# A change to a kernel

A Trainium2 kernel in raw Bass. Each change is traced through the code before it is run; then its result is given, and at the end why.

## The inputs

From the reference program:

~~~python
D_MODEL = 2048
BATCH = 1
SEQ = 256
DEPTH = 1
DEC_BATCH = 8
DEC_SEQ = 4
PAST_LEN = 2048
PAGE_SIZE = 128
D_MIX = D_MODEL
D_ATTN = D_MIX // 2
D_SSM = D_MIX - D_ATTN
HEAD_DIM = 64
N_HEADS = D_ATTN // HEAD_DIM
N_KV_HEADS = N_HEADS // 4
REP = N_HEADS // N_KV_HEADS
D_KV = N_KV_HEADS * HEAD_DIM
ROT_DIM = HEAD_DIM // 4
ROPE_THETA = 500000.0
WINDOW = 128
Q_BLOCK = 128
SSM_CH = 16
N_SSM_GROUPS = D_SSM // SSM_CH
SSM_STATE = 64
PROJ_COLS = D_ATTN + 2 * D_KV + D_SSM
N_EXPERT_GROUPS = 4
EXPERTS_PER_GROUP = 8
N_EXPERTS = N_EXPERT_GROUPS * EXPERTS_PER_GROUP
D_EXPERT = D_MODEL // 4
TOP_K_IN_GROUP = 2
DEEPNORM_ALPHA = (2.0 * DEPTH) ** 0.25
DEEPNORM_BETA = (8.0 * DEPTH) ** -0.25
LN_EPS = 1e-5
kernel_name = 'hymba_s5_swa_sink_hiermoe_deepnorm_adaln_step'
~~~

The reference program's inputs, by name, type and shape:

~~~text
x_prompt: float32 [1, 256, 2048]
x_sample: float32 [8, 4, 2048]
cache_k_win: float32 [1, 8, 128, 4, 64]
cache_v_win: float32 [1, 8, 128, 4, 64]
state_ssm_re: float32 [1, 8, 64, 64]
state_ssm_im: float32 [1, 8, 64, 64]
c_prompt: float32 [1, 2048]
c_sample: float32 [8, 2048]
ada_w: float32 [1, 2048, 12288]
ada_b: float32 [1, 12288]
w_in: float32 [1, 2048, 2560]
attn_sinks: float32 [1, 16]
ssm_lambda_re: float32 [1, 64, 64]
ssm_lambda_im: float32 [1, 64, 64]
ssm_log_step: float32 [1, 64]
ssm_b_re: float32 [1, 64, 64, 16]
ssm_b_im: float32 [1, 64, 64, 16]
ssm_c_re: float32 [1, 64, 16, 64]
ssm_c_im: float32 [1, 64, 16, 64]
ssm_d: float32 [1, 1024]
ssm_glu_w: float32 [1, 1024, 1024]
ssm_glu_b: float32 [1, 1024]
attn_norm_g: float32 [1, 1024]
ssm_norm_g: float32 [1, 1024]
w_out: float32 [1, 2048, 2048]
ln1_g: float32 [1, 2048]
ln1_b: float32 [1, 2048]
router_group_w: float32 [1, 2048, 4]
router_group_b: float32 [1, 4]
router_expert_w: float32 [1, 2048, 32]
router_expert_b: float32 [1, 32]
exp_w_gate: float32 [1, 32, 2048, 512]
exp_w_up: float32 [1, 32, 2048, 512]
exp_w_down: float32 [1, 32, 512, 2048]
ln2_g: float32 [1, 2048]
ln2_b: float32 [1, 2048]
~~~

## The kernel

This version passes the check below. Parts that the changes do not touch are left out, as marked.

~~~python
from contextlib import ExitStack
import numpy as np
import concourse.bass as bass
from concourse import mybir
F32 = mybir.dt.float32
I32 = mybir.dt.int32
ALU = mybir.AluOpType
ACT = mybir.ActivationFunctionType
AX = mybir.AxisListType
P = 128
D = 2048
KD = D // P
SEQ, NB, DS = 256, 8, 4
NS = NB * DS
T = SEQ + NS
# ... lines 16 to 20 left out
G, CH, ST = 64, 16, 64
NP = G // 2
# ... lines 23 to 36 left out
QC = 4
NC = T // QC
NSC = NS // QC
# ... lines 40 to 45 left out
C_ID, C_ONE, C_IOTA, C_ROT, C_SEL, C_N = 0, 128, 256, 320, 368, 528
# ... lines 47 to 114 left out
SHARED = {
    "last_ps": ("ct_ps", 1),
    "zt_ps": ("co_ps", 1),
    "z_logits": ("state_ps", 1),
# ... lines 119 to 140 left out
    "sct_ready": ("ssmx_free", 8),
    "lgs_ready": ("sum4_ready", 1),
    "zl_ready": ("ab_ready", 16),
    "h2a_ps": ("xt_ps", 12),
    "xf_ps": ("gx_ps", 5),
    "dr_ready": ("gx_ready", 5),
    "h2a_ready": ("sp_ready", 9),
    "y_all": ("rms_ready", 1),
    "lg_read": ("scale2_one", 1),
# ... lines 150 to 156 stand in the diff
def spread(ap, n):
    return ap.unsqueeze(len(ap.shape)).to_broadcast(list(ap.shape) + [n])
def spread_mid(ap, n):
    return ap.unsqueeze(1).to_broadcast([ap.shape[0], n, ap.shape[1]])
def build(nc, a, o, scratch):
    plan = chunk_plan()
    first = {}
    for n, c in enumerate(plan):
# ... lines 165 to 171 left out
    with ExitStack() as ctx:
# ... lines 173 to 175 left out
        X = sb("X", [P, 3, D])
        H = sb("H", [P, 3, D])
        MT = sb("MT", [P, KD, T])
        MOD = sb("MOD", [P, 4, 512])
        GE = sb("GE", [P, 2, D])
        BC = sb("BC", [P, 4, 8, P])
# ... lines 182 to 185 left out
        HF = sb("HF", [P, 2, NP])
# ... lines 187 to 192 left out
        sden = sb("sden", [P, NB])
# ... lines 194 to 198 left out
        bank = ctx.enter_context(nc.psum_tensor("bank", [P, 8, 512], F32))
        ident = con[:, C_ID:C_ID + P]
        ones = con[:, C_ONE:C_ONE + P]
        later = ring[:, 6:12, :].rearrange("p a b -> p (a b)")
        Hf = H[:, :, :].rearrange("p a b -> p (a b)")
        Xf = X[:, :, :].rearrange("p a b -> p (a b)")
        MODf = MOD[:, :, :].rearrange("p a b -> p (a b)")
        GEf = GE[:, :, :].rearrange("p a b -> p (a b)")
        BCf = BC[:, :, :, :].rearrange("p a b c -> p (a b c)")
        co = Hf[:, 3616:3616 + 7 * NP].rearrange("p (i q) -> p i q", i=7)
        H0 = Hf[:, 3104:3616].rearrange("p (c b q) -> p c b q", c=2, b=NB)
        tab = later[:, 8192:12288].rearrange("p (c q t) -> p c q t", c=2, q=NP)
        KC = BCf[:, 0:2048].rearrange("p (b d) -> p b d", b=NB)
        VC = BCf[:, 2048:4096].rearrange("p (b d) -> p b d", b=NB)
        kcT = later[:, 10240:12288].rearrange("p (b g w) -> p b g w", b=NB, g=2)
        UT = Hf[:, 3840:6144].rearrange("p (m r j) -> p m r j", m=8, r=QC)
        qkv = Xf[:, 0:3 * QKV].rearrange("p (b n) -> p b n", b=3)
        Pb = [Xf[:, 4608:5632].rearrange("p (h w) -> p h w", h=4), BCf[:, 2560:3584].rearrange("p (h w) -> p h w", h=4)]
        QS = Xf[:, 5632:6144].rearrange("p (b g r) -> p b g r", b=NB, g=2)
        crow = GEf[0:NROW, 0:2048]
        mod01 = Hf[:, 3840:4864].rearrange("p (v n) -> p v n", v=2)
        abT = Hf[:, 6048:6080].rearrange("p (k v q) -> p k v q", k=4, v=2)
        sum9 = Hf[:, 3072:3104]
        modT = Hf[:, 4864:5152].rearrange("p (v k r) -> p v k r", v=2, k=KD)
        QT = GEf[:, 0:8 * T].rearrange("p (i t) -> p i t", i=8)
# ... lines 224 to 230 stand in the diff
        def S(name):
            name = SHARED[name][0] if name in SHARED else name
            if name not in sems:
                sems[name] = ctx.enter_context(nc.semaphore(name))
            return sems[name]
# ... lines 236 to 240 left out
            def tick(self, ins):
                self.n += 1
                ins.then_inc(self.s, 1)
            def settle(self, eng):
                eng.wait_ge(self.s, self.n)
        dve_chain, pool_chain = Chain(S("dve_self")), Chain(S("pool_self"))
# ... lines 247 to 250 left out
        def load_chunks(sp, begin, end):
            for n in range(begin, min(end, len(plan))):
# ... lines 253 to 259 left out
                elif kind == "adaq":
# ... lines 261 to 263 left out
                elif kind == "qkv":
                    dst, src = dst.rearrange("p (k n) -> p k n", k=4), win[k][:, :, 512 * v:512 * v + 512]
                elif kind == "glu":
# ... lines 267 to 301 left out
        def ln_scale(dst, src, b, n):
            return nc.vector.tensor_scalar(dst[0:n, b, :], src[0:n, b, :], st[0:n, b, 24:25], st[0:n, b, 28:29],
                                           ALU.subtract, ALU.mult)
        def load_expert_chunk(sp, e, j, live=None):
# ... lines 306 to 308 left out
            else:
                w = a["exp_w_down"][0].rearrange("e (p j) d -> e p (j d)", j=4)
                src = w[bass.ds(e, 1), :, D * (j - 8):D * (j - 8) + D]
# ... lines 312 to 319 stand in the diff
        pw = Hf[:, 5152:5408].rearrange("p (c k q) -> p c k q", c=2, k=QC)
        Gk = Hf[:, 5408:5664].rearrange("p (c k q) -> p c k q", c=2, k=QC)
        tq = Hf[:, 5664:6048].rearrange("p (i k q) -> p i k q", i=4, k=3)
        lam = later[0:NP, 10240:10496].rearrange("p (c n) -> p c n", c=2)
        lstep = later[0:NP, 10496:10498]
        dt2 = later[0:NP, 10498:10500]
        cw = later[0:NP, 8192:10240].rearrange("p (i n) -> p i n", i=16)
        srow = later[:, 10752:11264].rearrange("p (j c n) -> p j c n", j=2, c=2)
        vrow = later[0:32, 11264:11392]
        abrow = later[0:8, 11392:11904]
# ... lines 330 to 335 stand in the diff
        wide = MODf.rearrange("p (i n) -> p i n", i=2)
# ... lines 337 to 343 stand in the diff
        XAs = later[:, 4096:4608]
        GX, GXs = later[:, 6144:8192], later[:, 8192:8704]
        Ps = Hf[:, 0:1280].rearrange("p (b w) -> p b w", b=NB)
        PTc = Hf[:, 1280:2304].rearrange("p (b r) -> p b r", b=NB)
        PTn = Xf[0:NS, 4608:5632].rearrange("p (b r) -> p b r", b=NB)
        tmp = BCf[:, 0:1024].rearrange("p (i n) -> p i n", i=2)
        SP = BCf[:, 1024:1536]
        rs_row = Hf[0:1, 2704:2704 + SEQ + P]
        sq_out = BCf[:, 1536:1792]
        sum4 = BCf[:, 1792:1792 + NS]
        OS = BCf[:, 3584:4096].rearrange("p (b d) -> p b d", b=NB)
        att = qkv[:, :, 0:DA]
        UNITS = [(n, g) for n in range(2) for g in range(NKV)]
        X_BANK, Y_BANK = 3, 7
# ... lines 358 to 360 left out
        L = later
        g_q, b_q = L[:, 8704:9216], L[:, 9216:9728]
        dot, sq_junk, w_s = L[:, 9728:10752].rearrange("p (i n) -> p i n", i=2), L[:, 10752:11264], L[:, 11264:11776]
        R4 = BCf[:, 2048:2560]
        R4T = BCf[:, 1824:1888].rearrange("p (k r) -> p k r", k=KD)
        RW4 = BCf[0:4, 1888:1924]
        rw = BCf[:, 2560:2560 + 576].rearrange("p (k e) -> p k e", k=KD)
        rwg = BCf[:, 3136:3200].rearrange("p (k e) -> p k e", k=KD)
        rwe = BCf[:, 3200:3712].rearrange("p (k e) -> p k e", k=KD)
        rbias = BCf[:, 3712:3748]
        rc = BCf[:, 3748:3748 + R_LTS]
        Q4 = BCf[:, 3968:4096]
        LTS = MODf[:, 32:160]
        RT = Hf[:, 4608:4608 + 960].rearrange("p (i b e) -> p i b e", i=10, b=3)
        SC = Hf[:, 5568:5824].rearrange("p (b q r) -> p b q r", b=2, q=4)
        SCT = Hf[:, 5824:6080].rearrange("p (b t) -> p b t", b=2)
        zero72 = Hf[0:1, 5824:5896]
        SUM = Hf[:, 6080:6128].rearrange("p (b i q) -> p b i q", b=2, i=6)
        sm = Hf[:, 6128:6144]
        Ss, Shs = Xf[:, 4608:5120], Xf[:, 5120:5632]
        LG = Xf[:, 5632:5740].rearrange("p (b e) -> p b e", b=3)
        RK = Xf[:, 5740:5868].rearrange("p (b e) -> p b e", b=4)
        rsm = Xf[:, 5868:5964].rearrange("p (i b c) -> p i b c", i=8, b=3)
        xt = Xf[:, 5964:6092].rearrange("p (i e) -> p i e", i=4)
        xf = Xf[:, 6092:6092 + NBLK]
        xk = Hf[:, 4704:4704 + 160].rearrange("p (e k) -> p e k", k=5)
        kc = MODf[:, 0:16]
# ... lines 388 to 463 left out
        def moe_dve(dve, rows_done, go, count, xe, end_of, first_of, behind, both, product, lg, gm, m1, m2):
            V = nc.vector
            def select(it):
# ... lines 467 to 475 left out
                V.tensor_scalar(slot_f[:, :, :], slot_f[:, :, :], float(SLOTS), None, ALU.subtract)\
                 .then_inc(S("sel_ready"), 1)
                dve.wait_ge(S("sel_ready"), it + 1)
# ... lines 479 to 560 left out
            V.tensor_tensor(rsm[:, 1, :, :], lg, gm.to_broadcast([P, 3, NEG]), ALU.subtract).then_inc(S("lg_sub"), 1)
            V.tensor_tensor(m2, m2, m1, ALU.subtract).then_inc(S("lg_sub"), 1)
# ... lines 563 to 569 left out
            for b in range(3):
                for i in range(2):
                    V.tensor_scalar(DW[:, b, i, :], ident, cwt[:, b, i:i + 1], None, ALU.mult).then_inc(S("dw_ready"), 1)
# ... lines 573 to 582 left out
        def moe_act(act):
            def rows_out(it):
                act.wait_ge(S("ga_ps"), it + 1)
                nc.scalar.copy(XG[:, 0, :], bank[:, 0, :]).then_inc(S("rows_ready"), 1)
            def turned_out(it):
                act.wait_ge(S("turn_ps"), it + 1)
                nc.scalar.copy(xT[:, 0, :, :], bank[:, 0, :].rearrange("p (k s) -> p k s", k=4)).then_inc(S("xg_ready"), 1)
            def body(e):
# ... lines 591 to 594 left out
                nc.scalar.copy(aT, bank[:, 3, 0:256].rearrange("p (j s) -> p j s", j=4)).then_inc(S("at_ready"), 1)
# ... lines 596 to 598 left out
                nc.scalar.copy(YS[:, 0, :], bank[:, 4, :]).then_inc(S("ys_act"), 1)
# ... lines 600 to 612 left out
        def moe_pe(pe):
            def gather_first(it):
                pe.wait_ge(S("sel_ready"), it + 1)
# ... lines 616 to 641 left out
            def body(e):
                place = pe.value_load(rint[0:1, bass.ds(e + I_PLACE, 1)], min_val=0, max_val=E - 1)
                pe.wait_ge(S("xg_ready"), 2 * e + 2)
                for k in range(KD):
                    if k == 4:
                        pe.wait_ge(S("sel_ready"), e + 2)
# ... lines 648 to 750 left out
        def tail_act(act):
            for i in range(5):
                act.wait_ge(S("g2_ps"), i + 1)
                dst = G2[:, 512 * i:512 * i + 512] if i < 4 else G2s
                nc.scalar.copy(dst, bank[:, (6, 7, 2, 3, 6)[i], :]).then_inc(S("g2_ready"), 1)
# ... lines 756 to 769 left out
        def tail_dve(dve):
# ... lines 771 to 783 left out
            def moments(b):
# ... lines 785 to 789 left out
                V.scalar_tensor_tensor(out=m[:, 3:4], in0=m[:, 1:2], scalar=EPS, in1=m[:, 2:3],
                                       op0=ALU.add, op1=ALU.subtract).then_inc(S("ln_var"), 1)
            def norm(b):
# ... lines 793 to 795 left out
                for h in range(2):
                    c = slice(h * D // 2, (h + 1) * D // 2)
                    x = X[:, b, c]
                    go(V.scalar_tensor_tensor(out=x, in0=x, scalar=m[:, 0:1], in1=GE[:, 0, c], op0=ALU.subtract, op1=ALU.mult))
# ... lines 800 to 808 left out
            V.scalar_tensor_tensor(out=mq[:, 26:27], in0=mq[:, 25:26], scalar=EPS, in1=mq[:, 23:24],
                                   op0=ALU.add, op1=ALU.subtract).then_inc(S("ln_var"), 1)
# ... lines 811 to 815 left out
            go(V.scalar_tensor_tensor(out=xq, in0=xq, scalar=mq[:, 24:25], in1=g2_q, op0=ALU.subtract, op1=ALU.mult))
# ... lines 817 to 821 left out
        with nc.Block() as block:
            @block.sync
            def _(sp):
# ... lines 825 to 837 left out
                        sp.wait_ge(S("smp_sq"), since("smp_sq") + 2)
                    load_expert_chunk(sp, 0, j)
                for j in range(PRE_RING, RING):
# ... lines 841 to 850 stand in the diff
                    pool.dma_start(lam[:, i, :], a[s][0].rearrange("(q h) n -> q (h n)", h=2)).then_inc(S("lam_in"), 16)
                pool.dma_start(lstep, a["ssm_log_step"][0].rearrange("(q h) -> q h", h=2)).then_inc(S("lam_in"), 16)
                for i, s in enumerate(("attn_norm_g", "ssm_norm_g", "ssm_glu_b", "ssm_d")):
# ... lines 854 to 856 left out
                pool_chain.tick(nc.gpsimd.memset(Cw[:, :, :, :], 0.0))
                pool_chain.settle(pool)
# ... lines 859 to 867 left out
                                           a[s][0].rearrange("(m q h) c n -> q h c m n", q=4, h=2)[q, h])\
                                .then_inc(S("c_in"), 16)
# ... lines 870 to 881 stand in the diff
                for g in range(NKV):
                    pool.dma_start(sinkc[32 * g:32 * g + 16, :],
                                   a["attn_sinks"][0, 4 * g:4 * g + 4].unsqueeze(1).to_broadcast([4, 4]).unsqueeze(2))\
                        .then_inc(S("sink_in"), 16)
                for i in range(2):
                    nc.gpsimd.memset(h_buf[:, i, :, :, NSC:NSC + 1], 0.0).then_inc(S("h0_ready"), 1)
                for m in range(8):
                    if m >= 2:
                        pool.wait_ge(S("y_out"), m - 1)
                    nc.gpsimd.tensor_copy(h_buf[:, m % 2, :, :, 0:NSC],
                                          H0[:, :, :, 4 * m:4 * m + 4].rearrange("p c b q -> p c q b"))\
                      .then_inc(S("h0_ready"), 1)
                pool.wait_ge(S("ssmx_ps"), 32)
# ... lines 895 to 911 left out
                for i, s in ((0, "k"), (1, "v")):
                    cache = (KC, VC)[i]
                    new = slice(DA + DKV * i, DA + DKV * i + DKV)
# ... lines 915 to 918 left out
                    for b in range(NB):
                        pool.dma_start(dst[WIN - DS:WIN, b, :], qkv[DS * b:DS * b + DS, 2, new]).then_inc(S("kv_out"), 16)
                pool.wait_ge(S("q_part_used"), 3)
                pool_chain.tick(nc.gpsimd.memset(QS[:, :, :, :], 0.0))
                pool_chain.settle(pool)
                pool.wait_ge(S("turned"), TURNS)
                for g in range(2):
                    for r in range(REP):
                        nc.gpsimd.tensor_copy(QS[:, :, g, 4 * r:4 * r + 4],
                                              QT[:, 4 * g + r, SEQ:T].rearrange("p (b t) -> p b t", b=NB))\
# ... lines 929 to 940 left out
                pool_chain.tick(nc.gpsimd.memset(R4, 0.0))
                pool_chain.settle(pool)
                for r, x in enumerate(("ln1_g", "ln1_b")):
# ... lines 944 to 950 left out
                pool.dma_start(GEf[:, 0:D], a["ln1_g"].to_broadcast([P, D])).then_inc(S("ln1_in"), 16)
                pool.dma_start(GEf[:, D:2 * D], a["ln1_b"].to_broadcast([P, D])).then_inc(S("ln1_in"), 16)
# ... lines 953 to 966 left out
            def _(act):
# ... lines 968 to 983 left out
                for i in range(12):
                    b, n = BLK[i // 4]
                    act.wait_ge(S("xt_ps"), i + 1)
                    nc.scalar.copy(MT[:, 4 * (i % 4):4 * (i % 4) + 4, P * b:P * b + n],
                                   bank[:, i % 4, 0:4 * n].rearrange("p (k t) -> p k t", k=4))\
                      .then_inc(S("xt_ready"), 1)
                def mod_in(j, v):
                    act.wait_ge(used, first[("adaq", j, 4 * v + 3)] + 1)
                    if j:
                        act.wait_ge(S("modt_ps"), j)
                    nc.scalar.copy(mod01[:, v, :].rearrange("p (k x) -> p k x", k=4),
# ... lines 995 to 1002 stand in the diff
                for i in range(4):
                    act.wait_ge(S("bct_ps"), i + 1)
                    c = i // 2
                    nc.scalar.mul(CT[:, c, 16 * (i % 2):16 * (i % 2) + 16, :],
                                  bank[:, i, :].rearrange("p (q n) -> p q n", q=16), -1.0 if c else 1.0)\
# ... lines 1008 to 1029 stand in the diff
                    if x:
                        act.wait_ge(S("q_part_used"), x)
                    for i in range(6):
# ... lines 1033 to 1038 left out
                            src = src.rearrange("p (g r d) -> p g r d", r=REP, g=2)
                        nc.scalar.copy(dst, src).then_inc(S("qkv_free"), 1)
                def turned(t, dst, src):
# ... lines 1042 to 1047 stand in the diff
                for b, n in BLK:
                    t = TURNS_KT + b
                    turned(t, KT[:, :, P * b:P * b + n],
# ... lines 1051 to 1060 left out
                nc.scalar.activation(Z[:, :, 0:SEQ].rearrange("p m (j r) -> p m r j", r=QC), UT[:, :, :, NSC:NC],
                                     ACT.Gelu_apprx_tanh).then_inc(S("z_ready"), 1)
                nc.scalar.activation(Z[:, :, SEQ:T].rearrange("p m (j r) -> p m r j", r=QC), UT[:, :, :, 0:NSC],
# ... lines 1064 to 1069 left out
                def glu_gate(m):
# ... lines 1071 to 1075 left out
                    nc.scalar.activation(gate[:, m, :], bank[:, 4 + m % 2, 0:T], ACT.Sigmoid, bias=vT[:, 16 + m:17 + m])\
# ... lines 1077 to 1086 left out
                for b in range(NB):
# ... lines 1088 to 1092 left out
                for i in range(4):
                    act.wait_ge(S("spt_ps"), i + 1)
                    dst = (PTc if i < 2 else PTn)[:, 4 * (i % 2):4 * (i % 2) + 4, :]
                    nc.scalar.copy(dst, bank[0:dst.shape[0], i, :].rearrange("p (b r) -> p b r", b=4))\
                      .then_inc(S("spt_ready"), 1)
                def parts_out(q):
# ... lines 1099 to 1104 left out
                    nc.scalar.copy(SP, bank[:, OUT_BANKS[q][2], :]).then_inc(S("parts_ready"), 1)
# ... lines 1106 to 1163 left out
                def copied(n, dst, src):
                    act.wait_ge(S("r4_ps"), n)
                    nc.scalar.copy(dst, src).then_inc(S("r4_out"), 1)
# ... lines 1167 to 1225 left out
            def _(dve):
# ... lines 1227 to 1272 left out
                dve_chain.tick(V.tensor_scalar(cw[:, A1, :], cw[:, AR, :], 1.0, None, ALU.subtract))
# ... lines 1274 to 1282 left out
                op(CI, T3, T1, ALU.subtract)
# ... lines 1284 to 1294 left out
                V.tensor_copy(co[:, :, :], bank[:, 7, 0:7 * NP].rearrange("p (i q) -> p i q", i=7))\
# ... lines 1296 to 1306 left out
                tt(pw[:, 0, 1, :], t0, t1, ALU.subtract), tt(pw[:, 1, 1, :], t2, t2, ALU.add)
                dve_chain.settle(dve)
                def power(dst, lo, hi, xr, xi):
# ... lines 1310 to 1315 left out
                    tt(dst[:, 0, lo:hi, :], w[0], w[1], ALU.subtract), tt(dst[:, 1, lo:hi, :], w[2], w[3], ALU.add)
# ... lines 1317 to 1320 left out
                for i in range(2):
                    cs, sn, mg = co[:, COS, :], co[:, SIN, :], co[:, MAG, :]
                    tt(t0, cs, cs, ALU.mult), tt(t1, sn, sn, ALU.mult), tt(t2, cs, sn, ALU.mult)
                    tt(mg, mg, mg, ALU.mult)
# ... lines 1325 to 1334 stand in the diff
                    for j, (g, x) in enumerate(((gr, 0), (gi, 1), (gr, 1), (gi, 0))):
                        tt(tmpB[:, j, :, :], g, Braw[:, x, :, :], ALU.mult)
# ... lines 1337 to 1345 stand in the diff
                    src = bank[:, 7, 0:8 * NROW].rearrange("p (v k r) -> p v k r", v=2, k=4)
                    dve.wait_ge(S("modt_ps"), j + 1)
                    dve_chain.tick(V.tensor_tensor(modT[:, 0, ks, :], src[:, 0, :, :], spread(abT[:, :, 0, j], NROW), ALU.add))
                    V.scalar_tensor_tensor(out=modT[:, 1, ks, :], in0=src[:, 1, :, :], scalar=1.0,
                                           in1=spread(abT[:, :, 1, j], NROW), op0=ALU.add, op1=ALU.add)\
                     .then_inc(S("modt_out"), 1)
                    dve.wait_ge(S("modt_out"), j + 1)
                    dve_chain.settle(dve)
                    smp = MT[:, ks, SEQ:T].rearrange("p k (b t) -> p k b t", b=NB)
                    dve_chain.tick(V.tensor_tensor(smp, smp, spread(modT[:, 1, ks, 1:NROW], DS), ALU.mult))
                    for k in range(4 * j, 4 * j + 4):
                        V.tensor_scalar(MT[:, k, 0:SEQ], MT[:, k, 0:SEQ], modT[:, 1, k, 0:1], modT[:, 0, k, 0:1],
# ... lines 1358 to 1371 stand in the diff
                        dve_chain.tick(i)
                    dve_chain.settle(dve)
                def ca_part(i, k):
                    a_r, a_i = spread(pw[:, 0, k, :], 2 * CH), spread(pw[:, 1, k, :], 2 * CH)
                    w = [wide[:, i, :].rearrange("p (q n) -> p q n", q=NP) for i in range(2)]
                    dr, di = CA[:, k, 0, :, :], CA[:, k, 1, :, :]
                    tt(dr, CT[:, 0, :, :], a_r, ALU.mult), tt(w[0], CT[:, 1, :, :], a_i, ALU.mult)
                    tt(di, CT[:, 1, :, :], a_r, ALU.mult), tt(w[1], CT[:, 0, :, :], a_i, ALU.mult)
                    dve_chain.settle(dve)
                    tt(dr, dr, w[0], ALU.add)
                    V.tensor_tensor(di, di, w[1], ALU.subtract).then_inc(S("ca_ready"), 1)
                    dve.wait_ge(S("ca_ready"), i + 1)
                    dve_chain.settle(dve)
# ... lines 1385 to 1391 left out
                while n < NPC:
                    pc, ps = spread(c[:, :, n - 1], n), spread(s[:, :, n - 1], n)
                    lo, hi = slice(0, n), slice(n, 2 * n)
                    w = [wide[:, i, 0:NP * n].rearrange("p (q n) -> p q n", q=NP) for i in range(2)]
# ... lines 1396 to 1398 left out
                    tt(c[:, :, hi], w[0], c[:, :, hi], ALU.subtract)
                    tt(s[:, :, hi], w[1], s[:, :, hi], ALU.add)
# ... lines 1401 to 1407 stand in the diff
                tt(w[2], H0[:, 1, :, :], a4r, ALU.mult), tt(w[3], H0[:, 0, :, :], a4i, ALU.mult)
                dve_chain.settle(dve)
# ... lines 1410 to 1421 stand in the diff
                    x = bank[:, X_BANK:X_BANK + 2, 0:4 * NC].rearrange("p h (l c j) -> p c h l j", l=2, c=2)
                    xr, xi = x[:, 0, :, :, NSC:NC], x[:, 1, :, :, NSC:NC]
                    def pairs(y):
                        return y.rearrange("p (h l) t -> p h l t", h=2)
                    dve.wait_ge(S("ssmx_ps"), 4 * m + 4)
# ... lines 1427 to 1429 left out
                    tt(hs[:, 0, :, :, :], hs[:, 0, :, :, :], x[:, 0, :, :, 0:NSC], ALU.add)
                    V.tensor_tensor(hs[:, 1, :, :, :], hs[:, 1, :, :, :], x[:, 1, :, :, 0:NSC], ALU.add)\
                     .then_inc(S("ssmx_free"), 1)
                    dve_chain.settle(dve)
                    tt(R[:, 0, :, :], R[:, 0, :, :], R[:, 1, :, :], ALU.add)
                    tt(R[:, 2, :, :], R[:, 2, :, :], R[:, 3, :, :], ALU.subtract)
# ... lines 1436 to 1449 left out
                    V.tensor_tensor(hb[:, 0, :, NSC + 1:], R[:, 0, :, :], R[:, 1, :, :], ALU.subtract)\
                     .then_inc(S("h_ready"), 1)
                    V.tensor_tensor(hb[:, 1, :, NSC + 1:], R[:, 2, :, :], R[:, 3, :, :], ALU.add).then_inc(S("h_ready"), 1)
                    dve.wait_ge(S("h_ready"), 2 * m + 2)
                    dve_chain.tick(V.tensor_copy(HF[:, :, q4], hb[:, :, :, NC]))
                def finish(m):
                    dve.wait_ge(S("y_out"), m + 1)
                    u = UT[:, m, :, :].rearrange("p r j -> p (r j)")
                    V.scalar_tensor_tensor(out=u, in0=u, scalar=vT[:, 24 + m:25 + m], in1=bank[:, Y_BANK, 0:T],
# ... lines 1459 to 1469 left out
                def rope(x):
                    lo, nh = ((DA, 4), (0, 8), (512, 8))[x]
                    dve.wait_ge(S("q_part_used"), x + 1)
                    for b, n in BLK:
# ... lines 1474 to 1481 left out
                        V.tensor_tensor(x1, w[0], w[1], ALU.subtract).then_inc(S("rope_ready"), 1)
# ... lines 1483 to 1539 left out
                V.tensor_tensor(sum4, sum4, ident[:, 96:128], ALU.add).then_inc(S("sum4_ready"), 1)
# ... lines 1541 to 1696 left out
                def moments(at, n, x):
# ... lines 1698 to 1700 left out
                    V.scalar_tensor_tensor(out=sm[:, at + 3:at + 4], in0=sm[:, at + 1:at + 2], scalar=EPS,
                                           in1=sm[:, at + 2:at + 3], op0=ALU.add, op1=ALU.subtract).then_inc(S("ms_ready"), 1)
# ... lines 1703 to 1726 left out
                stt(stf[:, 62:64], e_z2, EPS, v2(0), ALU.add, ALU.subtract).then_inc(S("ms_ready"), 1)
# ... lines 1728 to 1806 left out
                go(V.tensor_tensor(first_of, end_of, xe, ALU.subtract))
# ... lines 1808 to 1815 left out
            def _(pe):
                pe.wait_ge(S("con_in"), 16)
                pe.wait_ge(S("silu_c"), 1)
                for k in range(KD):
                    mm = pe.transpose(bank[:, 7, NROW * k:NROW * k + NROW], crow[:, k:D:KD], ident[0:NROW, 0:NROW])
                mm.then_inc(S("ct_ps"), 1)
                pe.wait_ge(S("ct_ready"), 1)
                def ada_quarter(j, v, i):
                    w = arrived(pe, first[("adaq", j, 4 * v + i)]).rearrange("p (k n) -> p k n", k=4)
                    if j and i == 0:
                        pe.wait_ge(S("mod01_in"), 2 * j - 1 + v)
# ... lines 1827 to 1830 left out
                def mod_turned(j):
                    pe.wait_ge(S("mod01_in"), 2 * j + 2)
# ... lines 1833 to 1840 left out
                def u_part(half, j):
                    pe.wait_ge(S("ht_ready"), 5 * j + 5)
                    w = arrived(pe, first[("qkv", 3 + half, j)]).rearrange("p (k n) -> p k n", k=4)
                    for m in range(4):
                        for k in range(4):
                            mm = pe.matmul(bank[:, 4 * half + m, 0:T], w[:, k, P * m:P * m + P], MT[:, 4 * j + k, :],
# ... lines 1847 to 1859 stand in the diff
                pe.wait_ge(S("vec_in"), 80)
                pe.transpose(bank[:, 7, 224:256], vrow, ident[0:32, 0:32])
                for k in range(4):
                    pe.transpose(bank[:, 7, 256 + 8 * k:264 + 8 * k], abrow[:, k:512:4], ident[0:8, 0:8])
                pe.wait_ge(S("cw_ready"), 1)
                for i in range(7):
                    mm = pe.transpose(bank[:, 7, NP * i:NP * i + NP], cw[:, i, :], ident[0:NP, 0:NP])
                mm.then_inc(S("co_ps"), 1)
                for i in range(12):
                    b, n = BLK[i // 4]
                    pe.wait_ge(S("xn_ready"), b + 1)
                    if i >= 4:
                        pe.wait_ge(S("xt_ready"), i - 3)
                    for k in range(4):
                        d = 512 * (i % 4) + k
                        mm = pe.transpose(bank[:, i % 4, n * k:n * k + n], X[0:n, b, d:d + 509:4], ident[0:n, 0:n])
                    mm.then_inc(S("xt_ps"), 1)
# ... lines 1877 to 1879 left out
                for c in range(2):
                    for j in range(2):
                        mm = pe.transpose(bank[:, 6, 256 * c + P * j:256 * c + P * j + P], srow[:, j, c, :], ident)
                mm.then_inc(S("state_ps"), 1)
                pe.wait_ge(S("co_ready"), 1)
                pe.wait_ge(S("c_in"), 16 * 16)
                pe.wait_ge(S("xt_ready"), 12)
                for i in range(4):
                    for m in range(4):
                        mm = pe.transpose(bank[:, i, P * m:P * m + P], Cw[:, i // 2, 4 * (i % 2) + m, :], ident)
# ... lines 1890 to 1905 left out
                mod_turned(3)
                u_part(0, 3)
# ... lines 1908 to 1928 stand in the diff
                def taps(h):
                    if h:
                        pe.wait_ge(S("kt_ready"), h)
                    pe.wait_ge(S("ca_ready"), QC)
                    for m in range(4):
                        for k in range(2):
                            for c in range(2):
                                for q in range(4):
                                    p = 16 * h + 4 * m + q
                                    g = slice(32 * q, 32 * q + 32)
# ... lines 1939 to 1941 left out
                                    mm = pe.matmul(out, AB0[:, c, p, :], src, start=(c == 0), stop=(c == 1))
                    mm.then_inc(S("kt_ps"), 1)
                def ssm_out(m):
# ... lines 1945 to 1948 left out
                    for k in range(QC):
                        for q in range(4):
                            g = slice(32 * q, 32 * q + 32)
                            pe.matmul(bank[g, Y_BANK, NC * k:T], KT4[g, m, k, :],
                                      UT[g, m, 0:QC - k, :].rearrange("p r j -> p (r j)"), start=(k == 0), stop=False)
                    pe.wait_ge(S("h0_ready"), m + 3)
                    pe.wait_ge(S("h_ready"), 2 * m + 2)
                    for c in range(2):
                        for r in range(QC):
                            for q in range(4):
                                mm = pe.matmul(bank[32 * q:32 * q + 32, Y_BANK, NC * r:NC * r + NC],
                                               CA[:, r, c, 4 * m + q, :], h_buf[:, m % 2, c, q, 0:NC],
                                               start=False, stop=(c == 1 and r == QC - 1))
                    mm.then_inc(S("y_out"), 1)
                def turn(t, n, tiles):
                    if t >= 2:
                        pe.wait_ge(S("turned"), t - 1)
                    for x, src in enumerate(tiles):
                        m = src.shape[1]
                        mm = pe.transpose(bank[0:m, turn_bank(t), n * x:n * x + n], src, ident[0:n, 0:n])
# ... lines 1969 to 1973 left out
                for s in range(12):
# ... lines 1975 to 1996 left out
                    if s == 9:
                        pe.wait_ge(S("ssmx_free"), 8)
# ... lines 1999 to 2344 left out
~~~

## The check

Each version is built for the chip and then run in the instruction-level simulator with its race detector on. The run must end, and the outputs must be finite and agree with the reference within bounds. A version can fail by a data race, a semaphore race, a deadlock, NaN or inf, wrong values, a read of memory that it has not written, or a refusal by the build. The simulator fills memory that was never written with NaN and refuses most reads of bytes that still belong to an earlier tile.

## Change 1, to the kernel above

~~~diff
--- before.py
+++ after.py
@@ -150,7 +150,8 @@
     "xf_ready": ("q4_ready", 1),
     "rint_ready": ("msq_ready", 2),
     "slots_ready": ("sel_ready", 3),
-    "x_first": ("sel_ready", 4),
+    "u2_ready": ("xt_ready", 12),
+    "u_act": ("mod01_in", 8),
 }
 def since(name):
     return SHARED[name][1]
@@ -224,7 +225,7 @@
         mask = GEf[:, 2304:2304 + M_N]
         PT = GEf[:, 2944:3968].rearrange("p (j h q) -> p j h q", j=2, h=4)
         KT = Hf[:, 3104:3680].rearrange("p (i t) -> p i t", i=2)
-        BT = [BC[:, :, :, :], GEf[:, :].rearrange("p (r m n) -> p r m n", r=QC, m=8)]
+        BT = [BCf.rearrange("p (q n) -> p q n", q=NP), GEf.rearrange("p (q n) -> p q n", q=NP)]
         CA = later[:, 0:8192].rearrange("p (k c q n) -> p k c q n", k=QC, c=2, q=NP)
         CT = Xf[:, 0:2048].rearrange("p (c q n) -> p c q n", c=2, q=NP)
         sems = {}
@@ -312,8 +313,7 @@
             sp.dma_start(ring[:, slot_of[j], :], src.rearrange("o p n -> (o p) n"),
                          cond=live).then_inc(landed[slot_of[j]], 16)
         AB0 = Xf[:, 2048:4096].rearrange("p (c q n) -> p c q n", c=2, q=NP)
-        ABk = later[:, 0:6144].rearrange("p (k c q n) -> p k c q n", k=3, c=2, q=NP)
-        AB = [AB0, ABk[:, 0, :, :, :], ABk[:, 1, :, :, :], ABk[:, 2, :, :, :]]
+        ABr = later[:, 0:8192].rearrange("p (c q r n) -> p c q r n", r=QC, c=2, q=NP)
         Cw = GEf[:, 2048:4096].rearrange("p (c m n) -> p c m n", c=2, m=8)
         tmpB = Hf[:, 0:2048].rearrange("p (i q n) -> p i q n", i=4, q=NP)
         Braw = Hf[:, 2048:3072].rearrange("p (c q n) -> p c q n", c=2, q=NP)
@@ -330,6 +330,8 @@
         MAG, COS, SIN, CR, CI, AR, AI, TH, RR, R2, T1, T2, T3, DEN, A1, KK = range(16)
         KT4 = Hf[:, 0:1024].rearrange("p (m k n) -> p m k n", m=8, k=QC)
         h_buf = Hf[:, 1024:1024 + 4 * QC * (NC + 1)].rearrange("p (b c q j) -> p b c q j", b=2, c=2, q=4)
+        U2 = [MODf[:, 1536 + NC * i:1536 + NC * i + NC] for i in range(7)] + [Hf[:, 2960:2960 + NC]]
+        U2 = [U2[0:4], U2[4:8]]
         HS = Hf[:, 2192:2704].rearrange("p (c b q) -> p c b q", c=2, b=NB)
         rope_w = Hf[:, 2704:2960].rearrange("p (i h d) -> p i h d", i=4, d=8)
         R = MODf.rearrange("p (i q t) -> p i q t", i=8, q=4)
@@ -337,7 +339,6 @@
         q_part = Xf[0:NS, 4608:6144].rearrange("p (j n) -> p j n", j=3)
         Z = later[:, 6144:8448].rearrange("p (m t) -> p m t", m=8)
         gate = Hf[:, 3840:6144].rearrange("p (m t) -> p m t", m=8)
-        zeros = Xf[:, 4096:4608]
         SR = later[:, 8448:8960].rearrange("p (c j n) -> p c j n", c=2, j=2)
         FR = later[0:64, 8960:9088]
         XA = [later[:, 0:2048], later[:, 2048:4096]]
@@ -841,10 +842,10 @@
                     sp.wait_ge(used, n_last + j - PRE_RING + 1)
                     load_expert_chunk(sp, 0, j)
                 moe_sp(sp)
-            def u_out(copy, m):
+            def u_out(copy, m, done):
                 src = bank[:, m, 0:T]
-                copy(UT[:, m, :, NSC:NC], src[:, 0:SEQ].rearrange("p (j r) -> p r j", r=QC)).then_inc(S("u_ready"), 1)
-                copy(UT[:, m, :, 0:NSC], src[:, SEQ:T].rearrange("p (j r) -> p r j", r=QC)).then_inc(S("u_ready"), 1)
+                copy(UT[:, m, :, NSC:NC], src[:, 0:SEQ].rearrange("p (j r) -> p r j", r=QC)).then_inc(S(done), 1)
+                copy(UT[:, m, :, 0:NSC], src[:, SEQ:T].rearrange("p (j r) -> p r j", r=QC)).then_inc(S(done), 1)
             @block.gpsimd
             def _(pool):
                 for i, s in ((0, "ssm_lambda_re"), (1, "ssm_lambda_im")):
@@ -870,12 +871,8 @@
                 for i, s in ((0, "state_ssm_re"), (1, "state_ssm_im")):
                     pool.dma_start(srow[:, :, i, :], a[s][0].rearrange("(j b) (q h) n -> (b q) j (h n)", j=2, h=2))\
                         .then_inc(S("state_in"), 16)
-                nc.gpsimd.memset(ABk[:, :, :, :, :], 0.0).then_inc(S("ab_clear"), 1)
-                pool.wait_ge(S("xt_ps"), 12)
-                nc.gpsimd.memset(AB0[:, :, :, :], 0.0).then_inc(S("ab_clear"), 1)
+                nc.gpsimd.memset(later[:, 0:8192], 0.0).then_inc(S("ab_clear"), 1)
                 pool.wait_ge(used, first[("qkv", 4, 0)] + 1)
-                pool_chain.tick(nc.gpsimd.memset(zeros, 0.0))
-                pool_chain.settle(pool)
                 pool.dma_start(sink[:, :], a["attn_sinks"].to_broadcast([P, NH])).then_inc(S("sink_in"), 16)
                 pool_chain.tick(nc.gpsimd.memset(sinkc[:, :], 0.0))
                 pool_chain.settle(pool)
@@ -995,8 +992,8 @@
                                    bank[:, 4 + v, :].rearrange("p (x k) -> p k x", k=4)).then_inc(S("mod01_in"), 1)
                 def b_out(i):
                     act.wait_ge(S("bct_ps"), i + 5)
-                    r, c, m = i // 4, i // 2 % 2, 4 * (i % 2)
-                    nc.scalar.copy(BT[c][:, r, m:m + 4, :], bank[:, 6, :].rearrange("p (m n) -> p m n", m=4))\
+                    m, c = i // 2, i % 2
+                    nc.scalar.copy(BT[c][:, 4 * m:4 * m + 4, :], bank[:, 6, :].rearrange("p (m n) -> p m n", m=4))\
                       .then_inc(S("bct_ready"), 1)
                 mod_in(0, 0)
                 mod_in(0, 1)
@@ -1008,22 +1005,40 @@
                       .then_inc(S("bct_ready"), 1)
                 mod_in(1, 0)
                 mod_in(1, 1)
+                act.wait_ge(S("ab_ready"), 16)
+                nc.scalar.copy(AB0, ABr[:, :, :, 3, :]).then_inc(S("ab_clear"), 1)
                 for i in range(15):
                     b_out(i)
                     if i % 4 == 3:
                         mod_in(2 + i // 8, i // 4 % 2)
                 mod_in(3, 1)
                 b_out(15)
+                def u_by_taps(m):
+                    if m >= 2:
+                        act.wait_ge(S("ssmx_ps"), 4 * m - 4)
+                    for q in range(4):
+                        for r in range(QC):
+                            mm = nc.scalar.copy(U2[m % 2][q][32 * r:32 * r + 32, :], UT[32 * q:32 * q + 32, m, r, :])
+                    mm.then_inc(S("u2_ready"), 1)
                 act.wait_ge(S("ca_ready"), QC)
                 for half in range(2):
                     act.wait_ge(used, first[("qkv", 3 + half, 3)] + 1)
-                    for m in (4 * half, 4 * half + 2):
-                        u_out(nc.scalar.copy, m)
+                    for m in (4 * half, 4 * half + 1):
+                        u_out(nc.scalar.copy, m, "u_act")
+                    if half == 0:
+                        act.wait_ge(S("u_act"), since("u_act") + 4)
+                        u_by_taps(0)
+                        u_by_taps(1)
+                act.wait_ge(S("u_ready"), 8)
+                act.wait_ge(S("u_act"), since("u_act") + 8)
+                u_by_taps(2)
                 for i in range(2):
                     act.wait_ge(S("kt_ps"), i + 1)
                     nc.scalar.copy(KT4[:, 4 * i:4 * i + 4, :, :],
                                    bank[:, Y_BANK, :].rearrange("p (m k n) -> p m k n", m=4, k=QC))\
                       .then_inc(S("kt_ready"), 1)
+                for m in range(3, 6):
+                    u_by_taps(m)
                 def qkv_out(x):
                     c = QKV_ORDER[x]
                     act.wait_ge(used, first[("qkv", c, 3)] + 1)
@@ -1042,6 +1057,8 @@
                     act.wait_ge(S("turn_a"), t + 1)
                     nc.scalar.copy(dst, src).then_inc(S("turned"), 1)
                 qkv_out(0)
+                u_by_taps(6)
+                u_by_taps(7)
                 qkv_out(1)
                 act.wait_ge(S("h_ready"), 16)
                 act.wait_ge(S("h0_ready"), 10)
@@ -1325,10 +1342,8 @@
                     dve_chain.settle(dve)
                     tt(cs, t0, t1, ALU.subtract), tt(sn, t2, t2, ALU.add)
                     dve_chain.settle(dve)
-                dve.wait_ge(S("state_ps"), 1)
-                dve_chain.tick(V.tensor_copy(H0, bank[:, 6, :].rearrange("p (c b q) -> p c b q", c=2, b=NB)))
                 def ab_part(i, k):
-                    dve.wait_ge(S("ab_clear"), 2 if k == 0 else 1)
+                    dve.wait_ge(S("ab_clear"), 1)
                     if i:
                         dve.wait_ge(S("ab_ready"), 4 * i)
                     gr, gi = spread(Gk[:, 0, k, :], CH), spread(Gk[:, 1, k, :], CH)
@@ -1337,9 +1352,9 @@
                     dve_chain.settle(dve)
                     for h in range(2):
                         r, c = slice(64 * h, 64 * h + 64), slice(16 * h, 16 * h + 16)
-                        V.tensor_tensor(AB[k][r, 0, :, c], tmpB[r, 0, :, :], tmpB[r, 1, :, :], ALU.subtract)\
+                        V.tensor_tensor(ABr[r, 0, :, 3 - k, c], tmpB[r, 0, :, :], tmpB[r, 1, :, :], ALU.subtract)\
                          .then_inc(S("ab_ready"), 1)
-                        V.tensor_tensor(AB[k][r, 1, :, c], tmpB[r, 2, :, :], tmpB[r, 3, :, :], ALU.add)\
+                        V.tensor_tensor(ABr[r, 1, :, 3 - k, c], tmpB[r, 2, :, :], tmpB[r, 3, :, :], ALU.add)\
                          .then_inc(S("ab_ready"), 1)
                 def h_quarter(j):
                     ks = slice(4 * j, 4 * j + 4)
@@ -1358,14 +1373,16 @@
                                         ALU.mult, ALU.add).then_inc(S("ht_ready"), 1)
                     dve_chain.settle(dve)
                     V.tensor_tensor(smp, smp, spread(modT[:, 0, ks, 1:NROW], DS), ALU.add).then_inc(S("ht_ready"), 1)
-                dve.wait_ge(S("xt_ready"), 12)
-                h_quarter(0)
                 dve.wait_ge(S("b_in"), 64)
                 ab_part(0, 3)
                 ab_part(1, 2)
-                h_quarter(1)
+                dve.wait_ge(S("state_ps"), 1)
+                dve_chain.tick(V.tensor_copy(H0, bank[:, 6, :].rearrange("p (c b q) -> p c b q", c=2, b=NB)))
+                dve.wait_ge(S("xt_ready"), 12)
+                h_quarter(0)
                 ab_part(2, 1)
                 ab_part(3, 0)
+                h_quarter(1)
                 h_quarter(2)
                 def go(*ins):
                     for i in ins:
@@ -1401,7 +1418,6 @@
                     dve_chain.settle(dve)
                     n *= 2
                 h_quarter(3)
-                ca_part(0, 3)
                 a4r, a4i = spread_mid(co[:, CR, :], NB), spread_mid(co[:, CI, :], NB)
                 w = [R[:, i, :, :].rearrange("p q t -> p (q t)").rearrange("p (b q) -> p b q", b=NB) for i in range(4)]
                 tt(w[0], H0[:, 0, :, :], a4r, ALU.mult), tt(w[1], H0[:, 1, :, :], a4i, ALU.mult)
@@ -1410,12 +1426,13 @@
                 tt(HS[:, 0, :, :], w[0], w[1], ALU.subtract), tt(HS[:, 1, :, :], w[2], w[3], ALU.add)
                 dve_chain.settle(dve)
                 dve.wait_ge(S("bct_ps"), 20)
-                for k in range(3):
-                    ca_part(k + 1, k)
+                dve.wait_ge(S("ab_clear"), 2)
+                for i, k in enumerate((3, 0, 1, 2)):
+                    ca_part(i, k)
                 for half in range(2):
                     dve.wait_ge(used, first[("qkv", 3 + half, 3)] + 1)
-                    for m in (4 * half + 1, 4 * half + 3):
-                        u_out(V.tensor_copy, m)
+                    for m in (4 * half + 2, 4 * half + 3):
+                        u_out(V.tensor_copy, m, "u_ready")
                 def states(m):
                     q4 = slice(4 * m, 4 * m + 4)
                     cs, sn = tab[:, 0, q4, :], tab[:, 1, q4, :]
@@ -1847,13 +1864,11 @@
                                            start=(j == 0 and k == 0), stop=(j == 3 and k == 3))
                     mm.then_inc(used, 1)
                 def b_turned(i):
-                    r, c = i // 4, i // 2 % 2
-                    pe.wait_ge(S("ab_ready"), 4 * r + 4)
+                    m, c = i // 2, i % 2
+                    pe.wait_ge(S("ab_ready"), 16)
                     pe.wait_ge(S("bct_ready"), i + 4)
-                    for m in range(4):
-                        mt = 4 * (i % 2) + m
-                        mm = pe.transpose(bank[:, 6, P * m:P * m + P],
-                                          AB[3 - r][:, c, 4 * mt:4 * mt + 4, :].rearrange("p q n -> p (q n)"), ident)
+                    for q in range(4):
+                        mm = pe.transpose(bank[:, 6, P * q:P * q + P], ABr[:, c, 4 * m + q, :, :].rearrange("p r n -> p (r n)"), ident)
                     mm.then_inc(S("bct_ps"), 1)
                 for i in range(4):
                     ada_quarter(0, 0, i)
@@ -1908,21 +1923,22 @@
                 pe.wait_ge(S("bct_ready"), 20)
                 for j in range(4):
                     u_part(1, j)
-                pe.wait_ge(S("u_ready"), 16)
+                pe.wait_ge(S("u_ready"), 8)
+                pe.wait_ge(S("u_act"), since("u_act") + 8)
                 def ssm_in(m, l):
                     if l:
                         pe.wait_ge(S("ssmx_ps"), 4 * m + 2)
-                    elif m:
-                        pe.wait_ge(S("ssmx_free"), m)
-                    for c in range(2):
-                        for r in range(QC):
-                            for q in (l, 2 + l):
-                                g = slice(32 * q, 32 * q + 32)
-                                x = NC * (2 * l + c)
-                                mm = pe.matmul(bank[:, X_BANK + q // 2, x:x + NC], BT[c][g, r, m, :], UT[g, m, r, :],
-                                               start=(r == 0), stop=(r == QC - 1))
-                                if c == 1 and r == QC - 1:
-                                    mm.then_inc(S("ssmx_ps"), 1)
+                    else:
+                        pe.wait_ge(S("u2_ready"), since("u2_ready") + m + 1)
+                        if m:
+                            pe.wait_ge(S("ssmx_free"), m)
+                    for q in (l, 2 + l):
+                        for c in range(2):
+                            x = NC * (2 * l + c)
+                            mm = pe.matmul(bank[:, X_BANK + q // 2, x:x + NC], BT[c][:, 4 * m + q, :], U2[m % 2][q],
+                                           start=True, stop=True)
+                            if c == 1:
+                                mm.then_inc(S("ssmx_ps"), 1)
                 def ada_ssm(s, part):
                     for v, k in ADA_SSM[s][2 * part:2 * part + 2]:
                         ada_step(pe, v, k, 3 + v)
~~~

### Trace

1. Hunks in order.
   - SHARED loses `x_first`. It gains `u2_ready` (xt_ready from 12) and `u_act` (mod01_in from 8).
   - `BT` becomes two [128, 32, 128] views of BCf and GEf.
   - `AB`/`ABk` become `ABr` over later[0:8192].
   - `U2` is seven 72-wide slices of MODf from 1536, plus Hf[2960:3032].
   - `zeros` is dropped. `u_out` takes a semaphore name.
   - Pool does one memset. ACT copies AB0 and adds `u_by_taps`.
   - On DVE, the H0 copy, ab parts, h quarters and ca parts move.
   - PE changes `b_turned`, the u waits and `ssm_in`.

2. Removed names. No printed line uses `zeros` or `x_first`, and no removed line used them beyond their definition and the memset. A use of `zeros` or of `since("x_first")` in the omitted lines would stop the build, but none is visible. The `xt_ps` 12 wait on Pool went with the AB0 memset it protected. The following `wait_ge(used, first[("qkv", 4, 0)] + 1)` stays.

3. Semaphore bases. xt_ready gets 12 increments from `range(12)`, all on ACT. Then `u_by_taps` adds 8, again on ACT, reaching 20. PE waits for 12+m+1, so m=0 needs 13 and m=7 needs 20. mod01_in gets four j times two v, which is 8. u_act adds 2 per m for m=0,1,4,5, giving 16, and the waits are 12 and 16. u_ready now comes from DVE for m=2,3,6,7, which is 8, and both PE and ACT wait for 8. The counts agree. Whether an omitted SHARED line also rests on these bases is not shown.

4. ab_clear. Pool increments once after its memset, and ACT once after `wait_ge(S("ab_ready"), 16)`. Could ACT satisfy DVE's wait for 1 in Pool's place? No: ab_ready needs the ab parts, and each of them waits for ab_clear 1. The wait for 2 before `ca_part` therefore means both.

5. ABr layout. Size is 2·32·4·32 = 8192. DVE writes `ABr[r, 0, :, 3 - k, c]` as [64, 32, 16], matching tmpB. Off-diagonal halves stay zero from the memset. The memset stops at 8192, where cw begins, and lam and srow lie higher. AB0 takes r index 3, which is k=0, with shape [128, 2, 32, 32] on both sides. AB0 overlies X block 1, whose last printed early reader is the PE transposes. ACT has passed `xt_ps` 12 before this copy, so that read is closed.

6. Transposes. For i=0: m=0, c=0, q 0..3, each [128,128] into bank 6. i=7: m=3, c=1. i=15: m=7, c=1. `b_out` uses the same m and c and stores at 4m:4m+4. PE waits for bct_ready i+4, hence for the prior evacuation. GEf starts out holding crow and Cw. The first c=1 store waits for bct_ps 6, after the crow and Cw transposes in PE order. Output partitions are 32r+n.

7. H0 now leaves bank 6 after two ab parts. Could `b_turned` overwrite it? It waits for ab_ready 16, and the H0 copy precedes `ab_part(2, 1)` on DVE, whose `settle` covers the ticked copy. Closed.

8. Deadlock around ab_ready 16. ACT does mod_in(0,·), CT and mod_in(1,·) before waiting. DVE needs state_ps, xt_ready 12 and modt_ps 1 for `h_quarter(0)`. mod_turned(0) needs only mod01_in 2. The last two ab parts need nothing from ACT's later work. h_quarter(1) comes after them, and mod_in(2,0) waits for modt_ps 2 after b_out(3). Formerly the sixteenth ab_ready needed h_quarter(1) too, so the new wait asks for less from the mod path. No cycle is visible.

9. CA over ABr. CA k=3 is later[6144:8192], now holding ABr data. All `ca_part` calls follow `bct_ps` 20 (sixteen B transposes done) and ab_clear 2 (AB0 copied). That is why moving ca_part(0,3) matters; closed.

10. U2 storage. The last MODf slice ends at 1536+7·72=2040. `wide[:, 1]` covers 1024:2048 and is written by ca_part. ACT starts after ca_ready 4, raised by the fourth `di` subtraction that reads w[1]. Hf[2960:3032] sits after rope_w and before sum9; its Braw reads finished before ab_ready 16. R slots 6 and 7 are MODf[1536:2048]. The printed `states` lines touch R 0..3 only, but lines 1427 to 1429 and 1436 to 1449 are left out. No overlap is shown.

11. U2 contents. `U2[m % 2][q][32 * r:32 * r + 32, :]` takes `UT[32 * q:32 * q + 32, m, r, :]`: 32 partitions, 72 columns, quadrant starts on both sides. Sixteen copies fill 128 rows in each of four tiles. Only the last increments, and the Trainium skill's PSUM page calls ScalarE's queue strict FIFO. DVE's dr and di pair is alike in that only di raises ca_ready. m=0,1 follow u_act 12; m=2,3 and up follow u_ready 8 and u_act 16. UT's in-place `finish(m)` waits for y_out m+1, behind ssm_in(m) and thus behind u2_ready.

12. U2 reuse. m=2 waits for ssmx_ps 4, m=5 for 16, m=7 for 24. Each is 4(m-2)+4, after the last read of that half. PE raises two per l, four per m, as before.

13. ssm_in mathematics. The old sum over r with K=32 becomes one K=128 product over (r, n). Rows match step 6: partition 32r+n of BT meets UT channel 32q+n at tap r. Each output is 72 columns at 0, 72, 144 or 216 of bank 3 or 4. `start=True` four times per bank clears bits, not data, as the Trainium skill's PSUM page says. Nothing accumulates afterwards, so the values survive.

14. ACT order in the SSM phase. u_by_taps(2) waits for ssm_in(0) before kt_ready is given. If PE ran taps(1) before ssm_in(0), both would stop. Similarly u_by_taps(5) needs ssm_in(3) before qkv_out(0), and u_by_taps(7) needs ssm_in(5) before qkv_out(1). The PE loop `for s in range(12)` is largely left out, so its placement cannot be read. ssm_in(0) itself needs only u_ready, u_act and u2_ready 13, all supplied before u_by_taps(2).

15. Lifetime of UT. ACT's m=4,5 stores cover columns 4992 to 5568, over modT, pw and part of Gk. ca_ready 4 follows their DVE reads. Columns 3840 to 4416 overlie mod01, which is read by mod_turned(3) ahead of u_part(0,3), so `used` orders it.

16. Weighing. No certain fault is found. Possible ones lie in unseen lines: the PE order against ACT's new waits, then R 6 and 7, then a remaining use of a dropped name. The riskiest printed access is U2 over `wide`, closed by `act.wait_ge(S("ca_ready"), QC)`, with reuse closed by the wait for `4 * m - 4`. The forecast is a pass.

Verdict before the run: it passes the check (chance of passing: 71 in 100).

### Result

The version passed the check. It also gave the right result on a Trainium2 chip.

## Why change 1 passed

A near version failed with a semaphore race:

~~~text
SemaphoreRace: DVE (I-1903) increments semaphore 181:u_ready from 8 to 9 and is not ordered after Activation (I-930)'s wait for it >= 8, which can be met by Activation (I-925) (incremented it to 1), Activation (I-926) (incremented it to 3), Activation (I-927) (incremented it to 5), Activation (I-928) (incremented it to 7) and also by Activation (I-925) (incremented it to 1), Activation (I-926) (incremented it to 3), Activation (I-927) (incremented it to 5) and this update: on hardware the wait may pass after either.
~~~

From that version to this one:

~~~diff
--- before.py
+++ after.py
@@ -152,4 +152,5 @@
     "slots_ready": ("sel_ready", 3),
     "u2_ready": ("xt_ready", 12),
+    "u_act": ("mod01_in", 8),
 }
 def since(name):
@@ -842,8 +843,8 @@
                     load_expert_chunk(sp, 0, j)
                 moe_sp(sp)
-            def u_out(copy, m):
+            def u_out(copy, m, done):
                 src = bank[:, m, 0:T]
-                copy(UT[:, m, :, NSC:NC], src[:, 0:SEQ].rearrange("p (j r) -> p r j", r=QC)).then_inc(S("u_ready"), 1)
-                copy(UT[:, m, :, 0:NSC], src[:, SEQ:T].rearrange("p (j r) -> p r j", r=QC)).then_inc(S("u_ready"), 1)
+                copy(UT[:, m, :, NSC:NC], src[:, 0:SEQ].rearrange("p (j r) -> p r j", r=QC)).then_inc(S(done), 1)
+                copy(UT[:, m, :, 0:NSC], src[:, SEQ:T].rearrange("p (j r) -> p r j", r=QC)).then_inc(S(done), 1)
             @block.gpsimd
             def _(pool):
@@ -1023,10 +1024,12 @@
                 for half in range(2):
                     act.wait_ge(used, first[("qkv", 3 + half, 3)] + 1)
-                    for m in (4 * half, 4 * half + 2):
-                        u_out(nc.scalar.copy, m)
+                    for m in (4 * half, 4 * half + 1):
+                        u_out(nc.scalar.copy, m, "u_act")
                     if half == 0:
-                        act.wait_ge(S("u_ready"), 8)
+                        act.wait_ge(S("u_act"), since("u_act") + 4)
                         u_by_taps(0)
                         u_by_taps(1)
+                act.wait_ge(S("u_ready"), 8)
+                act.wait_ge(S("u_act"), since("u_act") + 8)
                 u_by_taps(2)
                 for i in range(2):
@@ -1035,5 +1038,4 @@
                                    bank[:, Y_BANK, :].rearrange("p (m k n) -> p m k n", m=4, k=QC))\
                       .then_inc(S("kt_ready"), 1)
-                act.wait_ge(S("u_ready"), 16)
                 for m in range(3, 6):
                     u_by_taps(m)
@@ -1430,6 +1432,6 @@
                 for half in range(2):
                     dve.wait_ge(used, first[("qkv", 3 + half, 3)] + 1)
-                    for m in (4 * half + 1, 4 * half + 3):
-                        u_out(V.tensor_copy, m)
+                    for m in (4 * half + 2, 4 * half + 3):
+                        u_out(V.tensor_copy, m, "u_ready")
                 def states(m):
                     q4 = slice(4 * m, 4 * m + 4)
@@ -1922,5 +1924,6 @@
                 for j in range(4):
                     u_part(1, j)
-                pe.wait_ge(S("u_ready"), 16)
+                pe.wait_ge(S("u_ready"), 8)
+                pe.wait_ge(S("u_act"), since("u_act") + 8)
                 def ssm_in(m, l):
                     if l:
~~~

The easiest place to break was the wait that lets ACT start `u_by_taps(0)` midway through the `u_out` copies. In the near version ACT and DVE both incremented `u_ready`. Four increments each in the first half make 8, but DVE goes on to the second half gated only by `used`, which does not depend on ACT's wait having passed.

The message names DVE I-1903 taking the count from 8 to 9. Three ACT increments plus five from DVE therefore also make 8, so the wait could pass without ACT's fourth. The rule comes from the message: an increment that could stand in for another must be ordered after the wait, or after the increments that the wait counted.

Here `u_out(nc.scalar.copy, m, "u_act")` gives ACT its own count. Tiles 0 and 1 are both ACT's, so `act.wait_ge(S("u_act"), since("u_act") + 4)` can be met only by ACT's four increments, with the next issued behind the wait. DVE alone raises `u_ready`, and its waits ask for the full 8.

`u_act` shares a semaphore with `mod01_in`. Its first increment follows `used` for the first u half, which PE raises after `mod_turned(3)`, so PE's wait for 8 is already past. The old kernel also mixed producers, but its only printed wait, `pe.wait_ge(S("u_ready"), 16)`, asked for every increment.

The trace in hindsight. The forecast was right. Step 3 decided it, giving `u_act` 8 increments from ACT and `u_ready` 8 from DVE with waits 12, 16 and 8, but it stopped at "The counts agree" and never asked whether another engine's increments could meet the half-way wait. Step 4 asked that only of `ab_clear`. Step 15 used `used` for `mod01`'s bytes, not for the shared semaphore.

Steps 2, 10 and 14 left doubts on unprinted lines. The pass settles that no dropped name stops the build, that PE's order does not deadlock, and that no R 6 or 7 conflict was reported.

To carry over. When a wait is added partway through a semaphore's count, list every engine that increments it and check whether one can run ahead and supply counts meant to come from another. A wait for the full total does not carry that risk.
